# A change to a kernel

A Trainium2 kernel in raw Bass. Each change is traced through the code before it is run; then its result is given, and at the end why.

## The inputs

From the reference program:

~~~python
D_MODEL = 1024
BATCH = 1
SEQ = 128
DEPTH = 1
DEC_BATCH = 1
DEC_SEQ = 1024
PAST_LEN = 128
GRID_W = 64
HEAD_DIM = 64
ATTN_WIDTH = D_MODEL // 2
N_HEADS = ATTN_WIDTH // HEAD_DIM
N_KV_HEADS = max(N_HEADS // 4, 1)
Q_PER_KV = N_HEADS // N_KV_HEADS
KV_WIDTH = N_KV_HEADS * HEAD_DIM
CONV_WIDTH = D_MODEL - ATTN_WIDTH
CONV_K = 3
WINDOW = 128
BLOCK = 128
ROPE_BASE = 10000.0
AXIS_DIM = HEAD_DIM // 2
N_FREQ = AXIS_DIM // 2
N_GROUPS = 4
EXPERTS_PER_GROUP = 8
N_EXPERTS = N_GROUPS * EXPERTS_PER_GROUP
TOP_K = 2
D_EXPERT = D_MODEL // 4
IN_WIDTH = ATTN_WIDTH + 2 * KV_WIDTH + 3 * CONV_WIDTH
EPS = 1e-6
NEG = -1e30
SCALE = HEAD_DIM ** -0.5
kernel_name = "hybrid_swa_shortconv_hmoe_diffusion_step"
_drawn_inputs = setup_inputs
def setup_inputs(seed: int = 0) -> dict:
    key = jax.random.key(seed)
    ks = jax.random.split(key, 32)
    f32 = jnp.float32
    def nrm(k, shape, scale):
        return jax.random.normal(k, shape, f32) * scale
    L, D = DEPTH, D_MODEL
    return {
        "x_prompt": nrm(ks[0], (BATCH, SEQ, D), 1.0),
        "x_sample": nrm(ks[1], (DEC_BATCH, DEC_SEQ, D), 1.0),
        "cache_k": nrm(ks[2], (DEC_BATCH, DEPTH, PAST_LEN, N_KV_HEADS, HEAD_DIM), 1.0),
        "cache_v": nrm(ks[3], (DEC_BATCH, DEPTH, PAST_LEN, N_KV_HEADS, HEAD_DIM), 1.0),
        "c": nrm(ks[4], (DEC_BATCH, D), 1.0),
        "c_ctx": nrm(ks[5], (D,), 1.0),
        "w_mod": nrm(ks[6], (L, D, 6 * D), 0.5 * D ** -0.5),
        "b_mod": nrm(ks[7], (L, 6 * D), 0.02),
        "norm1_g": 1.0 + nrm(ks[8], (L, D), 0.02),
        "w_in": nrm(ks[9], (L, D, IN_WIDTH), D ** -0.5),
        "conv_w": nrm(ks[10], (L, CONV_K, CONV_WIDTH), CONV_K ** -0.5),
        "conv_b": nrm(ks[11], (L, CONV_WIDTH), 0.02),
        "sink": nrm(ks[12], (L, N_HEADS), 0.5),
        "attn_out_g": 1.0 + nrm(ks[13], (L, ATTN_WIDTH), 0.02),
        "conv_out_g": 1.0 + nrm(ks[14], (L, CONV_WIDTH), 0.02),
        "w_o": nrm(ks[15], (L, ATTN_WIDTH + CONV_WIDTH, D), (ATTN_WIDTH + CONV_WIDTH) ** -0.5),
        "norm2_g": 1.0 + nrm(ks[16], (L, D), 0.02),
        "w_coarse": nrm(ks[17], (L, D, N_GROUPS), D ** -0.5),
        "b_coarse": nrm(ks[18], (L, N_GROUPS), 0.01),
        "w_fine": nrm(ks[19], (L, D, N_EXPERTS), D ** -0.5),
        "b_fine": nrm(ks[20], (L, N_EXPERTS), 0.01),
        "w_gate": nrm(ks[21], (L, N_EXPERTS, D, D_EXPERT), D ** -0.5),
        "w_up": nrm(ks[22], (L, N_EXPERTS, D, D_EXPERT), D ** -0.5),
        "w_down": nrm(ks[23], (L, N_EXPERTS, D_EXPERT, D), D_EXPERT ** -0.5),
        "final_g": 1.0 + nrm(ks[24], (D,), 0.02),
    }
def setup_inputs(seed=0):
    import zlib
    import numpy as np
    out = dict(_drawn_inputs(seed))
    spreads = {}
    factors = {'norm1_g': 3.063,
     'conv_b': 8.0,
     'sink': 64.0,
     'attn_out_g': 8.0,
     'conv_out_g': 5.815,
     'norm2_g': 3.738,
     'b_coarse': 6.193,
     'b_fine': 8.0,
     'final_g': 8.106,
     'cache_k': 8.0,
     'cache_v': 8.0}
    for name, (base, spread) in spreads.items():
        noise = np.random.default_rng([zlib.crc32(name.encode()), seed]).standard_normal(out[name].shape)
        drawn = base * np.exp(spread * noise) if base else spread * noise
        out[name] = __import__('jax').numpy.asarray(drawn.astype(out[name].dtype))
    for name, factor in factors.items():
        out[name] = (out[name] * factor).astype(out[name].dtype)
    return out
~~~

## The kernel

This version passes the check below. Parts that the changes do not touch are left out, as marked.

~~~python
import concourse.bass as bass
from concourse import mybir
from contextlib import ExitStack
import numpy as np
P = 128
D = 1024
KD = D // P
N_LAT, N_CTX = 1024, 128
T = N_LAT + N_CTX
NT = T // P
NB = N_LAT // P
HD = 64
KV = 2
QG = 4
H = KV * QG
CG = 4
# ... lines 17 to 21 left out
IN_CHUNKS = 3 * CG + QG + 2
# ... lines 23 to 30 left out
def build(nc, a):
# ... lines 32 to 47 left out
    class Chain:
        def __init__(self, eng, name):
            self.eng, self.sem, self.count = eng, sem(name), 0
        def link(self, ins):
            ins.then_inc(self.sem, 1)
            self.count = self.count + 1
            self.eng.wait_ge(self.sem, self.count)
# ... lines 55 to 65 left out
    with root:
        sb = allocator(root)
        PS = root.enter_context(nc.psum_tensor("PS", [P, 8, 512], F32))
        ident = sb("ident", [P, P])
# ... lines 70 to 73 left out
        before = sb("before", [P, P])
# ... lines 75 to 85 left out
        cat = sb24("cat", [P, KD, T])
# ... lines 87 to 98 left out
        with ExitStack() as same:
            wmh = allocator(same)("wmh", [P, 2, 4 * T])
        h_hi = sb12("h_hi", [P, KD, T], F32R)
        with ExitStack() as same:
            xs = allocator(same)("xs", [P, NT, D])
        h_lo = sb12("h_lo", [P, KD, T], F32R)
# ... lines 105 to 135 left out
        s_wlo = sem("s_wlo")
        s_proj = sem("s_proj")
        s_xin = sem("s_xin")
        s_taken = sem("s_taken")
        s_wmb = sem("s_wmb")
        s_gemv2 = sem("s_gemv2")
        s_modp2 = sem("s_modp2")
        s_tap = sem("s_tap")
        s_y0 = sem("s_y0")
        s_ctx = sem("s_ctx")
        s_table = sem("s_table")
        s_raw = sem("s_raw")
        s_rot = sem("s_rot")
        s_rope = sem("s_rope")
        s_turned = sem("s_turned")
        s_nat = sem("s_nat")
# ... lines 152 to 156 left out
        kT = sb23("kT", [P, T])
        v_nat = sb23("v_nat", [P, NT, P])
        ckT = sb23("ckT", [P, P])
        cv = sb23("cv", [P, P])
        qT = cat[:, 0:QG, :]
        with ExitStack() as st:
# ... lines 163 to 170 left out
            work = [sb2(f"work{i}", [P, T]) for i in range(3)]
            rope_rot = sb2("rope_rot", [P, P])
# ... lines 173 to 177 left out
            wms = [wm] + [wmh[:, i, 0:KD * 512].rearrange("p (k n) -> p k n", k=KD)
                          for i in range(2)]
            def turned_rows(t):
                return PS[:, 2 * (t % 2):2 * (t % 2) + 2, :].rearrange("p a (k t) -> p (a k) t", k=4)
            cosT = wm[:, 0:2, :].rearrange("p a n -> p (a n)")
            sinT = wm[:, 2:4, :].rearrange("p a n -> p (a n)")
            xin_sb, u_sb, y_sb = work
            ck_raw = wm[:, 4, 0:P]
            nat = wm[:, 5, 0:P]
# ... lines 187 to 192 stand in the diff
            def groups(ap):
                return ap.rearrange("p (g n) -> p g n", g=TG)
            with nc.Block() as block:
                @block.sync
                def _(sp):
                    def first_slice(s):
                        if s == 3:
                            sp.wait_ge(s_gemv, 1)
                        sp.dma_start(wms[s % 3][:], a["w_mod"][s]).then_inc(s_wm[s % 3], 16)
                    def chunk(n):
                        if n >= 2:
                            sp.wait_ge(s_wlo, n - 1)
# ... lines 205 to 212 left out
                    def rows_in(part):
                        tiles_in = slice([0, 2, 5][part], [2, 5, 9][part])
                        sp.dma_start(xs[:, tiles_in, :], a["x_all"][:, tiles_in, :]
                                     ).then_inc(s_xload[part], 16)
                    sp.dma_start(craw[:], a["cvec"]).then_inc(s_cvec, 16)
                    rows_in(0)
                    sp.dma_start(ident[:], a["ident"]).then_inc(s_ident, 16)
# ... lines 220 to 233 left out
                    sp.dma_start(rope_rot[:], a["rope_rot"]).then_inc(s_ctx, 16)
                    sp.dma_start(cv[:], a["cache_v"]).then_inc(s_ctx, 16)
                    for n in range(2, IN_CHUNKS):
                        chunk(n)
                        if n - 1 < NEXTRA:
                            later_slice(n - 1)
                        if n == 12:
                            sp.wait_ge(s_gemv2, NEXTRA)
                            sp.dma_start(cosT, a["cos"]).then_inc(s_table, 16)
                            sp.dma_start(sinT, a["sin"]).then_inc(s_table, 16)
                            sp.dma_start(ck_raw, a["cache_k"]).then_inc(s_table, 16)
                    sp.wait_ge(s_nat, 5)
                    sp.dma_start(a["new_k"], nat[:, 0:P]).then_inc(s_kvout, 16)
                    sp.dma_start(a["new_v"], v_nat[:, NB, :]).then_inc(s_kvout, 16)
                    sp.wait_ge(s_ctx, 32)
                    sp.wait_ge(s_kvout, 32)
                @block.gpsimd
                def _(pool):
                    pool.wait_ge(s_modp2, NEXTRA)
# ... lines 253 to 261 left out
                    pool.tensor_tensor(fold[:, :, 0:2, :], fold[:, :, 0:2, :], fold[:, :, 2:4, :],
                                       ALU.add).then_inc(s_folding, 1)
                    pool.wait_ge(s_folding, 1)
                    pool.tensor_tensor(folded[:], fold[:, :, 0, :], fold[:, :, 1, :],
                                       ALU.add).then_inc(s_folding, 1)
                    pool.wait_ge(s_folding, 2)
                    gain = norm2_fold[64:96, :].unsqueeze(1).to_broadcast([32, 2, 32])
                    pool.tensor_tensor(fold[64:96, :, 2, :], folded[64:96, :, :], gain,
                                       ALU.mult).then_inc(s_folding, 1)
                    pool.wait_ge(s_folding, 3)
                    pool.tensor_tensor(folded[64:96, :, :], fold[64:96, :, 2, :], gain,
                                       ALU.add).then_inc(s_folding, 1)
# ... lines 274 to 283 left out
                def _(act):
# ... lines 285 to 306 left out
                    def h_high(k):
                        for c, tok in enumerate(KINDS):
# ... lines 309 to 323 left out
                    for half in range(2):
                        act.wait_ge(s_s1, 4 * half + 4)
                        for k in range(4 * half, 4 * half + 4):
                            h_high(k)
                    def take_xin(g):
                        act.wait_ge(s_proj, 3 * g + 1)
                        if g:
                            act.wait_ge(s_taken, 2 * g - 1)
                        act.activation(groups(xin_sb[:]), banks(3 * g % 2), ACT.Copy
                                       ).then_inc(s_xin, 1)
                    for n in range(2, NCONV):
# ... lines 335 to 340 left out
                        if n % 3 == 2:
                            act.wait_ge(s_taken, 2 * g + 1)
                            act.activation(y_sb[:], u_sb[:], ACT.Identity, bias=conv_b[:, g:g + 1],
                                           scale=conv_w[:, 3 * g + 1:3 * g + 2]).then_inc(s_y0, 1)
                    high(NCONV)
                    for n in range(NCONV, IN_CHUNKS + 1):
                        if n + 1 < IN_CHUNKS:
                            high(n + 1)
                        if n > NCONV:
# ... lines 350 to 360 stand in the diff
                def _(dve):
                    dve.memset(c_pad[:], 0.0).then_inc(s_fill, 1)
                    dve.memset(eps_col[:], EPS).then_inc(s_fill, 1)
                    dve.memset(ones[:], 1.0).then_inc(s_fill, 1)
                    dve.memset(modA[:], 0.0).then_inc(s_fill, 1)
                    dve.memset(mods[:], 0.0).then_inc(s_fill, 1)
                    def norm(t):
                        b = t % 2
                        dve.wait_ge(s_std, t + 1)
# ... lines 370 to 373 left out
                        dve.tensor_scalar(xn[b][:], xs[:, t, :], ssq[b][:, 0:1], None,
                                          ALU.mult).then_inc(s_xn, 1)
                    def low(n):
                        dve.wait_ge(s_whi, n + 1)
                        dve.tensor_tensor(w_lo[n % 2][:], w_raw[n % 2][:], raw(w_hi[n % 2][:]),
                                          ALU.subtract).then_inc(s_wlo, 1)
# ... lines 380 to 383 left out
                    def mod_row(s, bank):
                        dve.wait_ge(s_gemv, s + 1)
                        dve.tensor_tensor(modA[:, s * 512:s * 512 + 512], PS[:, bank, :],
                                          modA[:, s * 512:s * 512 + 512], ALU.add).then_inc(s_modp, 1)
                    def scales(half):
                        dve.wait_ge(s_mcol, 2 * half + 2)
                        mcol = PS[:, 6 + half, 0:32].rearrange("p (k c) -> p c k", c=2)
                        ks = slice(4 * half, 4 * half + 4)
                        for c in range(2):
                            dve.scalar_tensor_tensor(s1[:, c, ks], mcol[:, c, 8 + 4 * half:12 + 4 * half],
                                                     1.0, norm1_col[:, ks], ALU.add, ALU.mult
                                                     ).then_inc(s_s1, 1)
                            dve.tensor_copy(sh1[:, c, ks], mcol[:, c, ks]).then_inc(s_s1, 1)
                    def h_low(k):
                        h_now = work[1 + k % 2]
                        for c, tok in enumerate(KINDS):
                            dve.tensor_scalar(h_now[:, tok], cat[:, k, tok], s1[:, c, k:k + 1],
                                              sh1[:, c, k:k + 1], ALU.mult, ALU.add
# ... lines 402 to 416 left out
                    low(0)
# ... lines 418 to 424 left out
                    low(1)
# ... lines 426 to 433 left out
                    def keep_slice(m):
                        dve.wait_ge(s_gemv2, m + 1)
                        dst = mods[:, m * 512:m * 512 + 512]
                        dve.tensor_tensor(dst, PS[:, 6, :], dst, ALU.add).then_inc(s_modp2, 1)
                    for n in range(2, NCONV):
                        g = n // 3
                        if n % 3:
                            low(n)
                        if n - 2 < NEXTRA:
                            keep_slice(n - 2)
                        if n % 3 == 2:
                            dve.wait_ge(s_xin, g + 1)
                            dve.wait_ge(s_proj, n)
                            dve.tensor_tensor(groups(u_sb[:]), banks((n - 1) % 2),
                                              groups(xin_sb[:]), ALU.mult).then_inc(s_taken, 1)
                            dve.wait_ge(s_y0, g + 1)
                            w0, w2 = conv_w[:, 3 * g:3 * g + 1], conv_w[:, 3 * g + 2:3 * g + 3]
                            for m, (lo, hi, off, w) in enumerate([
                                    (1, N_LAT, -1, w0), (N_LAT + 1, T, -1, w0),
                                    (0, N_LAT - 1, 1, w2), (N_LAT, T - 1, 1, w2)]):
                                if m:
                                    dve.wait_ge(s_tap, 4 * g + m)
                                dve.scalar_tensor_tensor(
                                    y_sb[:, lo:hi], u_sb[:, lo + off:hi + off], w,
                                    y_sb[:, lo:hi], ALU.mult, ALU.add).then_inc(s_tap, 1)
                            low(n + 1)
                            dve.wait_ge(s_tap, 4 * g + 4)
                            dve.wait_ge(s_proj, n + 1)
                            dve.tensor_tensor(groups(cat[:, QG + g, :]), banks(n % 2),
# ... lines 463 to 498 stand in the diff
                        b = t % 2
                        pe.wait_ge(s_xn, t + 1)
                        if t >= 2:
                            pe.wait_ge(s_keptd if t % 2 else s_kept, t // 2)
                        cols = xn[b][:].rearrange("p (q k) -> p k q", k=KD)
                        for k in range(KD):
                            last = pe.transpose(PS[:, 2 * b + k // 4, (k % 4) * P:(k % 4 + 1) * P],
                                                cols[:, k, :], ident[:])
# ... lines 507 to 522 left out
                    def products(n, k):
                        b = n % 2
                        for g in range(TG):
                            o = PS[:, 3 * b + g, 0:TGN]
                            tok = slice(g * TGN, (g + 1) * TGN)
                            pe.matmul(o, w_hi[b][:, k, :], h_hi[:, k, tok],
                                      start=k == 0, stop=False)
                            pe.matmul(o, w_hi[b][:, k, :], h_lo[:, k, tok],
                                      start=False, stop=False)
                            last = pe.matmul(o, w_lo[b][:, k, :], h_hi[:, k, tok],
                                             start=False, stop=k == KD - 1)
                        if k == KD - 1:
                            last.then_inc(s_proj, 1)
                    def project(n):
                        pe.wait_ge(s_wlo, n + 1)
                        for k in range(KD):
                            products(n, k)
                    def slice_sum(m):
                        pe.wait_ge(s_wmb, 16 * (m + 1))
                        if m:
                            pe.wait_ge(s_modp2, m)
# ... lines 544 to 549 left out
                    for t in range(5):
                        turn(t)
                    pe.wait_ge(s_cpad, 1)
                    mod_sum(0, 4)
                    turn(5)
                    turn(6)
# ... lines 556 to 558 left out
                    turn(7)
                    turn(8)
# ... lines 561 to 564 left out
                    for k in range(KD):
                        pe.wait_ge(s_hlo, k + 1)
                        if k == 0:
                            pe.wait_ge(s_wlo, 1)
                        products(0, k)
                        if k == 0:
                            pe.wait_ge(s_wlo, 2)
                        if k < KD - 2:
                            products(1, k)
# ... lines 574 to 580 left out
                    for k in range(KD - 2, KD):
                        products(1, k)
                    slice_sum(0)
                    for n in range(2, NCONV):
                        g = n // 3
                        if n % 3 == 0:
                            pe.wait_ge(s_taken, 2 * g - 1)
                        if n % 3 == 1:
                            pe.wait_ge(s_taken, 2 * g)
                        if n % 3 == 2:
                            pe.wait_ge(s_xin, g + 1)
# ... lines 592 to 629 stand in the diff
        s_exp = sem("s_exp")
        s_inv = sem("s_inv")
        s_pT = sem("s_pT")
        s_pTs = [sem(f"s_pTs{v}") for v in range(KV)]
        s_pv = sem("s_pv")
        s_spread = sem("s_spread")
        s_spreadout = sem("s_spreadout")
        s_o = sem("s_o")
        s_wo = [sem(f"s_wo{i}") for i in range(2)]
# ... lines 639 to 647 left out
        with ExitStack() as st:
# ... lines 649 to 657 left out
            inv_row = sb3("inv_row", [P, QG * P])
            probs = [sb3(f"probs{i}", [P, 4 * P + 1]) for i in range(4)]
            pT = [sb3(f"pT{i}", [P, 4, KV, QG, P]) for i in range(2)]
            NBLK = NT
            NSTEP = NBLK * QG
# ... lines 663 to 666 left out
            def mask_of(b):
                first = 0 if 0 < b < NB else 4 * P
                return band[:, first:first + chunks_of(b) * P]
            with nc.Block() as block:
# ... lines 671 to 679 left out
                def _(pool):
                    for c in range(KD):
# ... lines 682 to 684 left out
                        pool.tensor_scalar(wo_g[:], wo_raw[c % 2][:], out_g[:, c:c + 1], 1.0,
                                           ALU.mult, ALU.mult).then_inc(s_wog, 1)
                        pool.wait_ge(s_wog, c + 1)
                        pool.tensor_scalar(wo_hi[:, c, :], wo_g[:], 1.0, 1.0, ALU.mult,
                                           ALU.mult).then_inc(s_wohi, 1)
# ... lines 690 to 693 left out
                def _(act):
                    def weigh(m, v):
                        b, slot, q = m // QG, 2 * (m % QG) + v, 2 * m + v
# ... lines 697 to 705 left out
                    def take(m):
                        b, j, n = m // QG, m % QG, chunks_of(m // QG)
# ... lines 708 to 717 left out
                    for s in range(NSTEP + 4):
# ... lines 719 to 723 left out
                        if s % QG == 3 and s >= QG:
                            take_inv(s // QG - 1)
                @block.vector
                def _(dve):
                    dve.wait_ge(s_sink, 32)
                    dve.tensor_scalar(neg_sink[:], neg_sink[:], -1.0, None, ALU.mult
# ... lines 730 to 734 left out
                    def negate(m, v):
                        b, slot, q = m // QG, 2 * (m % QG) + v, 2 * m + v
# ... lines 737 to 740 left out
                        dve.tensor_tensor_reduce(
                            out=scores[:, slot, 1:wide + 1], in0=PS[:, 2 * (m % 2) + v, 0:wide],
                            in1=mask_of(b), scale=-SCALE, scalar=neg_sink[:, slot:slot + 1],
                            op0=ALU.add, op1=ALU.min,
# ... lines 745 to 776 left out
                def _(pe):
# ... lines 778 to 792 left out
                    def turn(m, v):
# ... lines 794 to 802 left out
                    def values(b, c):
                        n = chunks_of(b)
                        if c == 0:
                            for v in range(KV):
                                pe.wait_ge(s_pTs[v], QG * (b + 1))
# ... lines 808 to 904 left out
        with ExitStack() as st:
# ... lines 906 to 996 left out
            def mix_gpsimd(pool):
                pool.memset(w_rt[:], 0.0).then_inc(s_clear4, 1)
                def fold_squares(t):
                    pool.wait_ge(s_csq, t + 1)
                    four = csq[:].rearrange("p (g c) n -> p g c n", g=2)
                    pool.tensor_tensor(four[:, :, 0:2, :], four[:, :, 0:2, :],
                                       four[:, :, 2:4, :], ALU.add).then_inc(s_folded, 1)
# ... lines 1004 to 1011 left out
                for n in range(3):
                    pool.indirect_dma_start(
                        out=xrows[:, n, :], out_offset=None, in_=h2_rows,
                        in_offset=bass.IndirectOffsetOnAxis(tabg[:, n:n + 1].bitcast(U32), 0),
                        bounds_check=T - 1, oob_is_err=False).then_inc(s_gx[n], 16)
# ... lines 1017 to 1105 left out
            def mix_vector(dve):
                chain.eng = dve
                link = chain.link
                def low(t):
                    dve.wait_ge(s_chi, t + 1)
                    if t >= 2:
                        dve.wait_ge(s_main, t - 1)
                    dve.tensor_tensor(cat_lo[t % 2][:], tile(cat, t), raw(cat_hi[t % 2][:]),
                                      ALU.subtract).then_inc(s_clo, 1)
# ... lines 1115 to 1119 left out
                def combine(t, c, n, conv, cols, ks):
# ... lines 1121 to 1123 left out
                    dve.scalar_tensor_tensor(conv[0], conv[1], grs[:, 1:2], conv[2],
                                             ALU.mult, ALU.add).then_inc(s_comb, 1)
# ... lines 1126 to 1131 left out
                    dve.tensor_tensor(tile(cat, t)[:, ks, :], chunks(mix[:, cols]),
                                      chunks(xt[t % 2][:, cols]), ALU.add).then_inc(s_x2, 1)
                def modulate(t, c, n, cols, ks):
                    dve.wait_ge(s_xr, t + 1)
                    dve.scalar_tensor_tensor(chunks(h2[t % 2][:, cols]), tile(cat, t)[:, ks, :],
                                             xss[:, 2:3], chunks(rows[:, c, 2, cols]),
                                             ALU.mult, ALU.mult).then_inc(s_h2a, 1)
                    dve.wait_ge(s_h2a, n + 1)
                    dve.tensor_tensor(h2[t % 2][:, cols], h2[t % 2][:, cols], rows[:, c, 1, cols],
                                      ALU.add).then_inc(s_h2, 1)
# ... lines 1142 to 1159 left out
                def logit(t, bank):
                    dve.wait_ge(s_route, t + 1)
                    dve.tensor_tensor(logits[:, t:t + 1, :], PS[:, bank:bank + 1, 0:NROUTE],
                                      b_rt[:].unsqueeze(1), ALU.add).then_inc(s_logit, 1)
# ... lines 1164 to 1175 left out
                def choose(b):
# ... lines 1177 to 1196 left out
                    dve.tensor_tensor(both[:, tiles, :], oh[:, 0, tiles, :], oh[:, 1, tiles, :],
                                      ALU.add).then_inc(s_both, 1)
# ... lines 1199 to 1243 left out
                def add_table(b):
# ... lines 1245 to 1248 left out
                    else:
                        dve.wait_ge(s_tabread, b)
                        dve.tensor_tensor(tabacc[:], PS[:, 7, TABLE:TABLE + 2 * NE], tabacc[:],
                                          ALU.add).then_inc(s_tabread, 1)
# ... lines 1253 to 1281 left out
                dve.tensor_scalar(xss[:, 4:5], xss[:, 0:1], 1.0 / D, float(EPS),
                                  ALU.mult, ALU.add).then_inc(s_bias, 1)
# ... lines 1284 to 1317 left out
            def mix_tensor(pe):
# ... lines 1319 to 1351 left out
                def turn(t):
# ... lines 1353 to 1435 left out
                placed(PS[:, 1, 0:NE], 3, slice(0, 1), first=False).then_inc(s_tabps, 1)
                pe.wait_ge(s_gate, 4)
                placed(PS[:, 2, 0:NE], 2, slice(1, 2), final=False)
                placed(PS[:, 2, 0:NE], 3, slice(1, 2), first=False).then_inc(s_gatesum, 1)
# ... lines 1440 to 1475 left out
        with ExitStack() as st:
# ... lines 1477 to 1512 left out
            with nc.Block() as block:
# ... lines 1514 to 1562 left out
                def _(pool):
                    mix_gpsimd(pool)
                    pool.wait_ge(s_tab, 4)
                    def gather(n):
                        if n >= 3:
                            pool.wait_ge(s_turnx, n - 2)
                        pool.indirect_dma_start(
                            out=xrows[:, n % 3, :], out_offset=None, in_=h2_rows,
                            in_offset=bass.IndirectOffsetOnAxis(tabg[:, n:n + 1].bitcast(U32), 0),
                            bounds_check=T - 1, oob_is_err=False).then_inc(s_gx[n % 3], 16)
# ... lines 1573 to 1589 left out
                    def one_round(r):
                        pool.wait_ge(s_tab, 4 * r + 8)
                        pool.sem_inc(s_pass, 1)
                        def one_expert(e, m):
# ... lines 1594 to 1597 left out
                            pool.indirect_dma_start(
                                out=xrows[:, 0, :], out_offset=None, in_=h2_rows,
                                in_offset=bass.IndirectOffsetOnAxis(oid[:, 0:1].bitcast(U32), 0),
                                bounds_check=T - 1, oob_is_err=False).then_inc(s_gx[0], 16)
# ... lines 1602 to 1688 left out
                def _(dve):
# ... lines 1690 to 1692 left out
                    link = chain.link
                    def low(n, h):
                        dve.wait_ge(s_hi, 2 * n + h + 1)
                        dve.tensor_tensor(gu_lo[:, n % 3, h, :], w_gu[:, n % 3, h, :],
                                          raw(gu_hi[n % 2][:, h, :]), ALU.subtract
                                          ).then_inc(s_lo, 1)
# ... lines 1699 to 1716 left out
                    def out(n):
                        dve.wait_ge(s_blend, n + 1)
                        dve.wait_ge(s_down, n + 1)
                        dve.tensor_tensor(halves(yrows[:, n % 2, :]), PS[:, 5:7, :],
                                          halves(yrows[:, n % 2, :]), ALU.mult).then_inc(s_y, 1)
# ... lines 1722 to 1725 left out
                    def read_table(done):
                        dve.wait_ge(s_tabps, done + 2)
                        dve.tensor_scalar(empty[:], PS[:, 7, 0:NE], 0.0, float(BIG), ALU.is_equal,
                                          ALU.mult).then_inc(s_empty, 1)
                        dve.wait_ge(s_empty, done)
                        dve.scalar_tensor_tensor(tab[:], PS[:, 7, 0:NE], -1.0, empty[:], ALU.add,
                                                 ALU.add).then_inc(s_tab, 1)
# ... lines 1733 to 1764 left out
                    def one_round(r):
# ... lines 1766 to 1772 left out
                        def one_expert(e, m):
# ... lines 1774 to 1796 left out
                            dve.tensor_tensor(halves(yrows[:, 0, :]), PS[:, 5:7, :],
                                              halves(yrows[:, 0, :]), ALU.mult).then_inc(s_y, 1)
# ... lines 1799 to 1802 left out
                    def combine(t):
                        x, first = yt[:, t, 0, :].rearrange("p (k n) -> p k n", k=KD), None
                        if t in DVE_SUMS:
                            dve.wait_ge(s_yt[t], 16)
                            dve.tensor_tensor(yt[:, t, 0, :], yt[:, t, 0, :], yt[:, t, 1, :],
                                              ALU.add).then_inc(s_dsum, 1)
                            dve.wait_ge(s_dsum, DVE_SUMS.index(t) + 1)
                            first = x
                        else:
                            dve.wait_ge(s_sum, PE_SUMS.index(t) + 1)
                            first = PS[:, 2 * (t % 4):2 * (t % 4) + 2, :].rearrange(
# ... lines 1814 to 1816 left out
                    def finish(t):
# ... lines 1818 to 1820 left out
                        dve.scalar_tensor_tensor(yt[:, t, 0, :], yt[:, t, 0, :], fss[:, t, 2:3],
                                                 fg[:], ALU.mult, ALU.mult).then_inc(s_fin, 1)
# ... lines 1823 to 1829 left out
                def _(pe):
# ... lines 1831 to 1843 left out
                    def products(o, hi, lo, x, h):
                        for k in range(4):
                            cols = slice(k * 2 * FE, (k + 1) * 2 * FE)
                            kk = 4 * h + k
                            pe.matmul(o, xT_hi[:, x, kk, :], hi[:, cols], start=kk == 0, stop=False)
                            pe.matmul(o, xT_hi[:, x, kk, :], lo[:, cols], start=False, stop=False)
                            last = pe.matmul(o, xT_lo[:, x, kk, :], hi[:, cols], start=False,
                                             stop=kk == KD - 1)
                        return last
                    def gate_up(n, h):
# ... lines 1854 to 1856 left out
                        elif h == 0 or n == 0:
# ... lines 1858 to 1860 left out
                        products(PS[:, n % 2, :], gu_hi[n % 2][:, h, :], gu_lo[:, n % 3, h, :],
                                 n % 2, h).then_inc(s_gu, 1)
                    def turn_a(n):
# ... lines 1864 to 1867 left out
                        for c in range(FC):
                            o = n % 2 * FE + c * P
                            last = pe.transpose(PS[:, 2, o:o + P], cols[:, c, :], ident[:])
                        last.then_inc(s_turna, 1)
                    def down(n):
# ... lines 1873 to 1876 left out
                        for half in range(2):
                            for c in range(FC):
                                cols = slice(c * D + half * 512, c * D + half * 512 + 512)
                                last = pe.matmul(PS[:, 5 + half, :], aT[:, n % 2, c, :],
# ... lines 1881 to 1904 left out
                    def one_round(r):
                        pe.wait_ge(s_match, 2 * r + PLACED + 2)
                        table()
                        def one_expert(e, m):
                            pe.wait_ge(s_gx[0], 16 * LAP + 16 * m + 16)
                            cols = xrows[:, 0, :].rearrange("p (q k) -> p k q", k=KD)
                            for k in range(KD):
                                last = pe.transpose(PS[:, 3 + k // 4, (k % 4) * P:(k % 4 + 1) * P],
                                                    cols[:, k, :], ident[:])
# ... lines 1914 to 1916 left out
                            for h in range(2):
                                last = products(PS[:, 0, :], gu_hi[0][:, h, :], gu_lo[:, 0, h, :],
# ... lines 1919 to 1922 left out
                            for c in range(FC):
                                last = pe.transpose(PS[:, 2, c * P:(c + 1) * P], acols[:, c, :],
                                                    ident[:])
# ... lines 1926 to 1928 left out
                            for half in range(2):
                                for c in range(FC):
                                    cols = slice(c * D + half * 512, c * D + half * 512 + 512)
                                    last = pe.matmul(PS[:, 5 + half, :], aT[:, 0, c, :],
# ... lines 1933 to 1940 left out
                    for t in PE_SUMS:
# ... lines 1942 to 1944 left out
                        for half in range(2):
                            for k in range(TOPK):
                                last = pe.matmul(PS[:, 2 * (t % 4) + half, :], ident[:],
                                                 yt[:, t, k, half * 512:half * 512 + 512],
# ... lines 1949 to 1952 left out
def kernel(**inputs):
    from concourse import bacc
    from concourse.bass_utils import run_bass_kernel_spmd
    x = {k: np.asarray(v) for k, v in inputs.items()}
    def cols(v, n=P):
        return v.reshape(-1, n).T
    pair = np.concatenate([np.r_[g * HD:(g + 1) * HD, (QG + g) * HD:(QG + g + 1) * HD]
                           for g in range(QG)])
    aw, kvw, cw = H * HD, KV * HD, CG * P
    conv0 = aw + 2 * kvw
# ... lines 1963 to 1969 stand in the diff
        return np.concatenate([head, v[:, 2 * D:]], axis=1)
    w_mod = by_chunk(x["w_mod"][0]).reshape(P, KD, MODS, 512).transpose(2, 0, 1, 3)
    w_o = x["w_o"][0][np.concatenate([pair, np.arange(aw, aw + cw)])].reshape(KD, P, D)
    percol = np.concatenate([
        x["norm1_g"][0].reshape(P, KD),
        x["conv_w"][0].reshape(3, CG, P).transpose(2, 1, 0).reshape(P, 3 * CG),
        cols(x["conv_b"][0]),
        cols(x["attn_out_g"][0][pair]), cols(x["conv_out_g"][0])], axis=1)
    f = np.float32
    freq = (f(10000.0) ** (-np.arange(16, dtype=f) / f(16))).astype(f)
    tok = np.arange(N_LAT)
    ang = np.stack([(tok // 64).astype(f)[:, None] * freq, (tok % 64).astype(f)[:, None] * freq])
    ang = np.concatenate([ang, ang], axis=2).transpose(0, 2, 1).reshape(HD, N_LAT)
    cos, sin = (np.tile(fn(ang).astype(f), (KV, 1)) for fn in (np.cos, np.sin))
    rot = np.zeros((P, P), f)
# ... lines 1985 to 1988 left out
    q, m = np.arange(P)[:, None], np.arange(P)[None, :]
    free, before, after = np.zeros((P, P)), np.where(m >= q, 0, NEG), np.where(m <= q, 0, NEG)
    band = np.concatenate([free, before, free, after, free, free, after], axis=1).astype(f)
    selcol = np.zeros((P, 2), f)
# ... lines 1993 to 1995 left out
    row_id = ((np.arange(NT)[None, None, :] * P + np.arange(P)[:, None, None]) * TOPK
              + np.arange(TOPK)[None, :, None] + 1).astype(f)
    slot_id = np.tile(np.arange(P, dtype=f), (P, 1))
    w_gu = np.concatenate([x["w_gate"][0].reshape(NE, P, KD, FE),
                           x["w_up"][0].reshape(NE, P, KD, FE)], axis=3)
    w_gu = w_gu.reshape(NE, P, 2, KD * FE).transpose(0, 2, 1, 3)
    erow = np.stack([np.arange(NE), np.arange(NE) // PER_GROUP]).astype(f)
    arrays = {
        "x_all": np.concatenate([x["x_sample"][0], x["x_prompt"][0]]).reshape(NT, P, D
                                                                              ).transpose(1, 0, 2),
        "cvec": np.stack([x["c"][0], x["c_ctx"]], axis=1).reshape(P, KD, 2),
        "w_mod": w_mod, "b_mod": np.repeat(by_chunk(x["b_mod"]), 2, axis=0), "w_in": w_in, "w_o": w_o,
        "percol": percol,
        "cache_k": x["cache_k"].reshape(P, P), "cache_v": x["cache_v"].reshape(P, P),
        "sink": x["sink"].reshape(KV, QG).T.reshape(1, H), "norm2_g": x["norm2_g"], "final_g": x["final_g"][None],
        "w_route": np.concatenate([x["w_coarse"][0], x["w_fine"][0]], 1).reshape(KD, P, NROUTE
                                                                              ).transpose(1, 0, 2),
        "b_route": np.concatenate([x["b_coarse"], x["b_fine"]], axis=1),
        "w_gu": w_gu,
        "w_down": x["w_down"][0].reshape(NE, P, FE // P * D),
        "ident": np.eye(P, dtype=f), "rope_rot": rot, "cos": cos, "sin": sin, "band": band,
# ... lines 2017 to 2019 left out
    outs = {"y_all": (T, D), "new_k": (P, P), "new_v": (P, P)}
    arrays = {f"in_{k}": np.ascontiguousarray(v) for k, v in arrays.items()}
# ... lines 2022 to 2029 left out
    return (y[N_LAT:][None], y[:N_LAT][None], got["new_k"].reshape(1, 1, N_CTX, KV, HD),
            got["new_v"].reshape(1, 1, N_CTX, KV, HD))
~~~

## The check

Each version is built for the chip and then run in the instruction-level simulator with its race detector on. The run must end, and the outputs must be finite and agree with the reference within bounds. A version can fail by a data race, a semaphore race, a deadlock, NaN or inf, wrong values, a read of memory that it has not written, or a refusal by the build. The simulator fills memory that was never written with NaN and refuses most reads of bytes that still belong to an earlier tile.

## Change 1, to the kernel above

~~~diff
--- before.py
+++ after.py
@@ -187,6 +187,7 @@
             XPART = [0, 0, 1, 1, 1, 2, 2, 2, 2]
             KINDS = [slice(0, N_LAT), slice(N_LAT, T)]
             NCONV = 3 * CG
+            V_PARTS = [4, 4, 1]
             NEXTRA = MODS - 4
             def banks(s):
                 return PS[:, 3 * s:3 * s + 3, 0:TGN]
@@ -350,11 +351,13 @@
                             act.wait_ge(s_proj, n)
                             if n == 13:
                                 act.wait_ge(s_taken, 8)
-                            elif n < 18:
-                                act.wait_ge(s_rope, n - 13)
+                            elif n == 14:
+                                act.wait_ge(s_rope, 1)
+                                act.wait_ge(s_turned, 1)
+                            elif n == 15:
+                                act.wait_ge(s_turned, 4)
                             else:
-                                act.wait_ge(s_rope, 5)
-                                act.wait_ge(s_turned, 1)
+                                act.wait_ge(s_rope, n - 14)
                             act.activation(groups(work[0][:]), banks((n - 1) % 2),
                                            ACT.Copy).then_inc(s_raw, 1)
                 @block.vector
@@ -463,36 +466,38 @@
                                               groups(y_sb[:]), ALU.mult).then_inc(s_taken, 1)
                     turn = chain
                     chain.eng = dve
-                    for n in range(NCONV, IN_CHUNKS):
-                        if n + 1 < IN_CHUNKS:
-                            low(n + 1)
-                        c = n - 13
-                        if 0 <= c < 5:
-                            if c == 0:
-                                dve.wait_ge(s_table, 48)
-                            dve.wait_ge(s_raw, c + 1)
-                            turn.link(dve.tensor_tensor(work[1][:, 0:N_LAT], work[0][:, 0:N_LAT],
-                                                        cosT, ALU.mult))
-                            dve.wait_ge(s_rot, c + 1)
-                            turn.link(dve.tensor_tensor(
-                                work[2][:, 0:N_LAT].rearrange("p (a n) -> p a n", a=2),
-                                PS[:, 6:8, :], sinT.rearrange("p (a n) -> p a n", a=2), ALU.mult))
-                            if c < QG:
-                                turn.link(dve.tensor_copy(qT[:, c, N_LAT:T], work[0][:, N_LAT:T]))
-                                dve.tensor_tensor(qT[:, c, 0:N_LAT], work[1][:, 0:N_LAT],
-                                                  work[2][:, 0:N_LAT], ALU.add).then_inc(s_rope, 1)
-                            else:
-                                turn.link(dve.tensor_copy(kT[:, N_LAT:T], work[0][:, N_LAT:T]))
-                                dve.tensor_tensor(kT[:, 0:N_LAT], work[1][:, 0:N_LAT],
-                                                  work[2][:, 0:N_LAT], ALU.add).then_inc(s_rope, 1)
+                    def rope(i, c, dst):
+                        dve.wait_ge(s_raw, c + 1)
+                        turn.link(dve.tensor_tensor(work[1][:, 0:N_LAT], work[0][:, 0:N_LAT],
+                                                    cosT, ALU.mult))
+                        dve.wait_ge(s_rot, i + 1)
+                        turn.link(dve.tensor_tensor(
+                            work[2][:, 0:N_LAT].rearrange("p (a n) -> p a n", a=2),
+                            PS[:, 6:8, :], sinT.rearrange("p (a n) -> p a n", a=2), ALU.mult))
+                        turn.link(dve.tensor_copy(dst[:, N_LAT:T], work[0][:, N_LAT:T]))
+                        dve.tensor_tensor(dst[:, 0:N_LAT], work[1][:, 0:N_LAT],
+                                          work[2][:, 0:N_LAT], ALU.add).then_inc(s_rope, 1)
+                    def turned_values(part):
+                        dve.wait_ge(s_turned, part + 2)
+                        first, nb = 4 * part, V_PARTS[part]
+                        src = PS[:, 7 - part % 2, 0:nb * P].rearrange("p (b n) -> p b n", n=P)
+                        dve.tensor_copy(v_nat[:, first:first + nb, :], src).then_inc(s_nat, 1)
+                    low(13)
+                    low(14)
+                    dve.wait_ge(s_table, 48)
+                    rope(0, 0, kT)
                     dve.wait_ge(s_turned, 1)
                     dve.tensor_copy(nat[:, 0:P], PS[:, 6, 0:P]).then_inc(s_nat, 1)
                     dve.tensor_copy(ckT[:], PS[:, 6, P:2 * P]).then_inc(s_nat, 1)
-                    for part, blocks in enumerate([range(0, 4), range(4, 8), range(8, 9)]):
-                        dve.wait_ge(s_turned, part + 2)
-                        first, nb = blocks[0], len(blocks)
-                        src = PS[:, 6 + (part + 1) % 2, 0:nb * P].rearrange("p (b n) -> p b n", n=P)
-                        dve.tensor_copy(v_nat[:, first:first + nb, :], src).then_inc(s_nat, 1)
+                    low(15)
+                    turned_values(0)
+                    turned_values(1)
+                    low(16)
+                    turned_values(2)
+                    rope(1, 2, qT[:, 0, :])
+                    low(17)
+                    for g in range(1, QG):
+                        rope(g + 1, g + 2, qT[:, g, :])
                 @block.tensor
                 def _(pe):
                     def turn(t):
@@ -592,38 +597,51 @@
                         project(n)
                         if n - 1 < NEXTRA:
                             slice_sum(n - 1)
-                    pe.wait_ge(s_ctx, 32)
-                    for n in range(NCONV, IN_CHUNKS + 1):
-                        if n < IN_CHUNKS:
-                            if n < 14:
-                                pe.wait_ge(s_taken, n - 5)
-                            else:
-                                pe.wait_ge(s_raw, n - 13)
-                            project(n)
-                        c = n - 13
-                        if 0 <= c < 5:
-                            pe.wait_ge(s_raw, c + 1)
-                            if c == 0:
-                                pe.wait_ge(s_modp2, NEXTRA)
-                            else:
-                                pe.wait_ge(s_rope, c)
-                            for half in range(2):
-                                last = pe.matmul(PS[:, 6 + half, :], rope_rot[:],
-                                                 work[0][:, half * 512:half * 512 + 512],
-                                                 start=True, stop=True)
-                            last.then_inc(s_rot, 1)
-                    pe.wait_ge(s_rope, 5)
-                    pe.wait_ge(s_table, 48)
-                    pe.transpose(PS[:, 6, 0:P], work[0][:, N_LAT:T], ident[:])
-                    pe.transpose(PS[:, 6, P:2 * P], ck_raw, ident[:]).then_inc(s_turned, 1)
-                    pe.wait_ge(s_raw, 6)
-                    for part, blocks in enumerate([range(0, 4), range(4, 8), range(8, 9)]):
-                        if part:
+                    def rotate(i, c):
+                        pe.wait_ge(s_raw, c + 1)
+                        pe.wait_ge(s_rope, i)
+                        for half in range(2):
+                            last = pe.matmul(PS[:, 6 + half, :], rope_rot[:],
+                                             work[0][:, half * 512:half * 512 + 512],
+                                             start=True, stop=True)
+                        last.then_inc(s_rot, 1)
+                    def turn_keys():
+                        pe.wait_ge(s_rope, 1)
+                        pe.transpose(PS[:, 6, 0:P], work[0][:, N_LAT:T], ident[:])
+                        pe.transpose(PS[:, 6, P:2 * P], ck_raw, ident[:]).then_inc(s_turned, 1)
+                    def turn_values(part):
+                        if part == 0:
+                            pe.wait_ge(s_raw, 2)
+                        else:
                             pe.wait_ge(s_nat, part + 1)
-                        for m, t in enumerate(blocks):
-                            last = pe.transpose(PS[:, 6 + (part + 1) % 2, m * P:(m + 1) * P],
+                        for m in range(V_PARTS[part]):
+                            t = 4 * part + m
+                            last = pe.transpose(PS[:, 7 - part % 2, m * P:(m + 1) * P],
                                                 work[0][:, t * P:(t + 1) * P], ident[:])
                         last.then_inc(s_turned, 1)
+                    pe.wait_ge(s_ctx, 32)
+                    for n in range(NCONV, IN_CHUNKS):
+                        if n < 14:
+                            pe.wait_ge(s_taken, n - 5)
+                        else:
+                            pe.wait_ge(s_raw, n - 13)
+                        pe.wait_ge(s_wlo, n + 1)
+                        for k in range(KD):
+                            products(n, k)
+                            if n == 14 and k == 4:
+                                turn_keys()
+                            if n == 15 and k == 1:
+                                turn_values(2)
+                        if n == 13:
+                            pe.wait_ge(s_table, 48)
+                            pe.wait_ge(s_modp2, NEXTRA)
+                            rotate(0, 0)
+                        if n == 14:
+                            turn_values(0)
+                            turn_values(1)
+                        if n >= 15:
+                            rotate(n - 14, n - 13)
+                    rotate(4, 5)
         s_sink = sem("s_sink")
         s_score = sem("s_score")
         s_masked = sem("s_masked")
@@ -1963,7 +1981,7 @@
     order = [pair]
     conv_cols = [np.r_[conv0 + part * cw + g * P:conv0 + part * cw + (g + 1) * P]
                  for g in range(CG) for part in (2, 1, 0)]
-    order = np.concatenate([*conv_cols, pair, np.r_[aw:conv0]])
+    order = np.concatenate([*conv_cols, np.r_[aw:conv0], pair])
     w_in = x["w_in"][0][:, order].reshape(P, KD, IN_CHUNKS, P).transpose(2, 0, 1, 3)
     def by_chunk(v):
         head = v[:, 0:2 * D].reshape(-1, 2, P, 2, 4).transpose(0, 3, 1, 4, 2).reshape(-1, 2 * D)
~~~

### Trace

1. Hunks in order.
 - Setup: `V_PARTS = [4, 4, 1]`, a Python list, no memory.
 - ACT: new waits on `s_rope` and `s_turned` before the copies of `banks((n - 1) % 2)` into `work[0]`.
 - DVE: `rope(i, c, dst)` and `turned_values(part)`. Touched: work[0..2], PSUM banks 6 and 7, kT, qT, v_nat, nat, ckT, `s_rope`, `s_nat`, and `low(13..17)` in new places.
 - PE: `rotate`, `turn_keys`, `turn_values`, interleaved with the projections. Banks 0-5 hold projections, 6-7 the rest. `s_rot` and `s_turned` are incremented.
 - Host: the columns of w_in now end with k, v, q0..q3.

2. Chunk numbering. IN_CHUNKS = 12 + 4 + 2 = 18 and NCONV = 12. `np.r_[aw:conv0]` is 256 columns, so chunk 12 = k, 13 = v, 14..17 = q0..q3. ACT at loop n copies chunk n-1 and brings `s_raw` to n-12: k is 1, v 2, q0 3, q1 4, q2 5, q3 6. DVE calls `rope(0, 0, kT)` (raw 1), `rope(1, 2, qT[:, 0, :])` (raw 3), then g = 1..3 with c = 3, 4, 5 (raw 4, 5, 6). PE calls `rotate(0, 0)`, then `rotate(n - 14, n - 13)` = (1,2), (2,3), (3,4), then `rotate(4, 5)`. The indices match the host order.

3. Is work[0] overwritten too early?
 - n=14 (v over k) waits rope 1 and turned 1. The k rotation, the k reads and the key transpose are then done.
 - n=15 (q0 over v) waits `s_turned` 4. The count goes keys 1, then parts 0, 1, 2 to 2, 3, 4, so all nine v transposes have completed.
 - n=16, 17, 18 wait rope 2, 3, 4, the ropes of q0, q1, q2.
 The linked tensor_copy precedes each rope increment. work[0] is safe.

4. Are projection banks reused too early? PE at n=14 waits raw 1 (chunk 12 copied), n=15 raw 2, n=16 raw 3, n=17 raw 4. Each is chunk n-2, the same parity. n=12 and 13 keep `s_taken` 7 and 8. Transposes into banks 6/7 in the middle of a group clear bits only in their own bank, since the Trainium skill's PSUM page makes the zero region one bank by written quadrants, so the open sums in 0-5 keep theirs.

5. Deadlock trial. The body of `high` is left out; the order below needs nothing beyond `s_proj` n-1 and a loaded w_raw.
 - DVE: low(13), low(14). ACT issues high(14) before raw 1, and it needs at most chunk 12 done, which needs taken 7 and wlo 13, both present.
 - PE: chunk 13, then table 48 and modp2. SP sends the tables after chunk(12). rotate(0,0) gets raw 1 and gives rot 1; DVE gives rope 1.
 - PE: chunk 14 with wlo 15 present. At k == 4 `turn_keys` sees rope 1 and gives turned 1. DVE gives nat 1, 2, then low(15), for which ACT issued high(15) at n=14 before its waits.
 - ACT gives raw 2; PE turn_values(0) gives turned 2; turn_values(1) waits nat 2 and gives turned 3. DVE gives nat 3, 4, then low(16), whose high(16) is issued at n=15 after chunk 14.
 - PE: chunk 15 has wlo 16; after k=1 turn_values(2) waits nat 3 and gives turned 4. ACT gives raw 3. DVE gives nat 5 and enters rope(1,2).
 - Chunk 16 needs wlo 17 (low(16)); chunk 17 needs wlo 18, and low(17) follows rope 2, which needs only rot 2 from PE before that. The chain ends.

6. Banks 6/7, first uses. rotate(0) writes both after modp2 NEXTRA, so keep_slice has read bank 6. turn_keys writes bank 6 after rope 1. turn_values(0) writes bank 7 (7 - 0), also after rope 1 in PE order. turn_values(1) writes bank 6 after nat 2, so the nat and ckT copies have left. turn_values(2) writes bank 7 after nat 3, so the part 0 copy has left.

7. Next writer: `rotate(1, 2)` at the end of n=15. It writes `PS[:, 6 + half, :]`, both banks whole. Pending DVE reads are part 1 from bank 6 (increment nat 4) and part 2 from bank 7, `PS[:, 7 - part % 2, 0:nb * P]` with part=2 and nb=1 (increment nat 5). What does PE hold by then? Its waits are `pe.wait_ge(s_raw, c + 1)` = raw 3 and `pe.wait_ge(s_rope, i)` = rope 1. Rope 1 dates from the k rope, before any v copy.

8. Could raw 3 carry the order indirectly? ACT's n=15 copy waits proj 15 and `s_turned` 4. `s_turned` 4 is PE's own increment, which stood after nat 3 only. high(16) is also ahead of it; its unseen waits could involve `s_whi`, the w_raw load or `s_wlo`, but wlo 17 is low(16), which itself waits for high(16), so at most wlo 16 is available. That is low(15), issued before turned_values(0). SP's chunk(16) waits wlo 15. PE's own `s_wlo` wait for chunk 15 is also 16. wlo 17, which would follow the part 1 copy in DVE order, is waited for only at chunk 16, after rotate(1,2).

9. So neither nat 4 nor nat 5 is seen by PE before it overwrites banks 6 and 7. The old code put the value turns last, so no rotation followed them. The rest of chunk 15 (k = 2..7, 54 matmuls) and ACT's copy normally give DVE time, which makes right values likely, but elapsed time is no order. If DVE lags, for instance in low(16) before the part 2 copy, PE writes a bank that DVE still reads. The PSUM page asks for a semaphore guard by bank and quadrant.

10. Remaining places. rotate(2,3), (3,4), (4,5) wait rope 2, 3, 4, each after the DVE read of the previous rotation, so these close. SP's `s_nat` 5 covers nat and v_nat block 8. Weight buffers: low(14), moved early, still waits whi 15. Operands are plain fp32 copies and transposes, with one PSUM input per DVE instruction.

11. Weighing: ordering elsewhere holds, no cycle appears, and the host permutation agrees. The one fault is rotate(1,2) overwriting banks 6/7 with nothing ordering it behind turned_values(1) and turned_values(2). The missing edge is absent on every schedule, so the race detector is expected to report a data race on PSUM.

Verdict before the run: it fails with a data race (chance of passing: 6 in 100).

### Result

The version failed with a data race.

~~~text
PsumBankConflict: PSUM bank conflict (core 0): PE WRITE(PS) and the earlier DVE READ(PS) both use PSUM bank 6, partitions 0-31, and nothing orders them: the earlier instruction is DVE instruction #119 and engine PE is only synchronized with DVE instructions through #118.
Prior Instruction I-564 : DVE TensorCopy wait:S[s_turned]>=3 out=[dt.float32@v_nat_set+512:[[1152, 128], [1, 512]]] in=[dt.float32@PS_set+3072:[[4096, 128], [1, 512]]]  update:S[s_nat]++1
Current Instruction I-2053 :  PE Matmult wait:S[s_rope]>=1 out=[dt.float32@PS_set+3072:[[4096, 128], [1, 512]]] in=[dt.float32@work0_set:[[1152, 128], [1, 512]], dt.float32@rope_rot_set:[[128, 128], [1, 128]]] start_tensor_calc=True stop_tensor_calc=True tile_size=(128, 128) tile_position=(0, 0) 
~~~

## Trying a fix

Steps 7 to 9 found it. I-2053 is `rotate(1, 2)`'s bank-6 matmul, holding `s_rope` 1. DVE #119, I-564, is `turned_values(1)`'s copy, bringing `s_nat` to 4. Bank 7's copy brings 5, so `s_nat` 5 before that rotation guards both.

~~~diff
--- before.py
+++ after.py
@@ -641,4 +641,6 @@
                             turn_values(1)
                         if n >= 15:
+                            if n == 15:
+                                pe.wait_ge(s_nat, 5)
                             rotate(n - 14, n - 13)
                     rotate(4, 5)
~~~

The count is two key copies plus three value copies, exactly 5, so both banks are read before `rotate(1, 2)`. The new risk is a cycle: the last copy needs `s_turned` 4, given inside chunk 15, and `low(16)`, whose `high(16)` likely needs only chunk 14 and a loaded weight buffer. Neither needs the rotation. Later rotations follow in PE order and keep their `s_rope` waits. A second race hidden behind the first seems unlikely. Chance of passing: 92 in 100.

The patched version passed the check.

The pass confirms that `s_nat` 5 orders both value copies before `rotate(1, 2)` and that no cycle arises; the patched version was not run on a chip. The patch cures the fault and keeps the whole change. It gives up the overlap of that rotation with the last value copies, and with `low(16)`, which stands before the last of them. The forecast's word on `high(16)` guesses at left-out lines. The check reports no other fault.

## Why change 1 failed

The rule comes from the message and from the Trainium skill's PSUM page: PE and DVE need an order wherever they use one bank and quadrant. On a chip an overlap raises `PSUM_COLLISION` and spoils reads; by the code, a read that comes after the write would take rotation results. Before the change the value turns followed all rotations, so in this block no rotation came after them.

The trace in hindsight. The verdict was right, by the right cause. Step 7 decided it with the pending reads and PE's two waits, and step 8 closed the indirect paths through `s_raw` and `s_wlo`. The count in step 9 holds: six k values of nine matmuls give 54. Step 10 is false in "low(14), moved early": the old loop also ran `low(14)` at n = 13, before its first rope. Step 1's "`low(13..17)` in new places" is false for 13 and 14 likewise. Steps 5 and 8 reasoned about the left-out body of `high`.

To carry over. When PSUM work is moved ahead of another user of the same banks, list the last read of each bank and check that the next PE write in the same Block is ordered after it, for instance by that read's count, by the count of a later compute instruction or drain of the same engine, or by a chain through another engine that holds such a count. An earlier read's count, or PE's own semaphore passed back through ACT, does not give that order.
